# A change to a kernel

A Trainium2 kernel in raw Bass. Each change is traced through the code before it is run; then its result is given, and at the end why.

## The inputs

From the reference program:

~~~python
D_MODEL = 1024
BATCH = 1
SEQ = 256
DEPTH = 2
N_META = 16
DN_HEADS = 4
DN_DK = 128
DN_DV = 128
DN_CONV = 5
DN_CHUNK = 64
DIFF_HEADS = 4
DIFF_D = 64
DIFF_DV = 2 * DIFF_D
MLA_HEADS = 4
MLA_NOPE = 128
MLA_ROPE = 64
MLA_DV = 128
MLA_Q_RANK = 256
MLA_KV_RANK = 128
ROPE_THETA = 10000.0
T5_BUCKETS = 32
T5_MAX_DIST = 128
Q_BLOCK = 128
D_MIX = DN_HEADS * DN_DV + DIFF_HEADS * DIFF_DV + MLA_HEADS * MLA_DV
IN_SPLITS = (
    DN_HEADS * DN_DK,
    DN_HEADS * DN_DK,
    DN_HEADS * DN_DV,
    DN_HEADS * DN_DV,
    2 * DN_HEADS,
    2 * DN_HEADS,
    2 * DIFF_HEADS * DIFF_D,
    2 * DIFF_HEADS * DIFF_D,
    DIFF_HEADS * DIFF_DV,
    MLA_Q_RANK,
    MLA_KV_RANK,
    MLA_ROPE,
)
IN_COLS = 2 * DN_HEADS * DN_DK + 2 * DN_HEADS * DN_DV + 4 * DN_HEADS + 4 * DIFF_HEADS * DIFF_D + DIFF_HEADS * DIFF_DV + MLA_Q_RANK + MLA_KV_RANK + MLA_ROPE
D_FF = 2816
N_EXPERTS = 8
TOP_K = 2
D_FF_EXPERT = 3584
RMS_EPS = 1e-6
~~~

The reference program's inputs, by name, type and shape:

~~~text
x: float32 [1, 256, 1024]
meta_tokens: float32 [16, 1024]
rel_bias_table: float32 [32, 4]
attn_norm_w: float32 [2, 1024]
w_in: float32 [2, 1024, 4048]
dn_conv_w: float32 [2, 5, 1536]
dn_a_log: float32 [2, 2, 4]
dn_dt_bias: float32 [2, 2, 4]
dn_norm_w: float32 [2, 128]
diff_q_norm_w: float32 [2, 64]
diff_k_norm_w: float32 [2, 64]
diff_lambda: float32 [2, 4, 64]
diff_subln_w: float32 [2, 128]
mla_q_lat_norm_w: float32 [2, 256]
mla_w_uq: float32 [2, 256, 768]
mla_kv_lat_norm_w: float32 [2, 128]
mla_w_ukv: float32 [2, 128, 1024]
mla_q_norm_w: float32 [2, 192]
mla_k_norm_w: float32 [2, 192]
w_out: float32 [2, 1536, 1024]
ffn_norm_w: float32 [2, 1024]
ffn_w_gate: float32 [1, 1024, 2816]
ffn_w_up: float32 [1, 1024, 2816]
ffn_w_down: float32 [1, 2816, 1024]
router_w: float32 [1, 1024, 8]
moe_w_gate: float32 [1, 8, 1024, 3584]
moe_w_up: float32 [1, 8, 1024, 3584]
moe_w_down: float32 [1, 8, 3584, 1024]
~~~

## The kernel

This version passes the check below. Parts that the changes do not touch are left out, as marked.

~~~python
import math
from contextlib import ExitStack
import numpy as np
import concourse.bass as bass
from concourse import mybir
F32 = mybir.dt.float32
F32R = mybir.dt.float32r
ALU = mybir.AluOpType
ACT = mybir.ActivationFunctionType
AX = mybir.AxisListType
P = 128
D = 1024
KT = D // P
SEQ = 256
META = 16
T = SEQ + META
DEPTH = 2
H = 4
# ... lines 19 to 21 left out
MR = 64
# ... lines 23 to 28 left out
NEXP = 8
FE = 3584
EPS = 1e-6
BUCKETS = 32
# ... lines 33 to 40 left out
NPAR = 93
M_ID, M_ONE, M_B64, M_B16, M_TRI, M_TRIM = 0, 1, 2, 3, 4, 6
M_LV = 7
# ... lines 44 to 49 stand in the diff
PART = UNIT // 2
SPLITS = 4
def shape_constants():
    j, i = np.meshgrid(np.arange(P), np.arange(P), indexing="ij")
    mats = np.zeros((P, NMAT, P), np.float32)
    mats[:, M_ID] = j == i
    mats[:, M_ONE] = 1
# ... lines 57 to 69 left out
    rot = np.zeros((MR, 2, T), np.float32)
    rot[:, 0] = np.tile(np.cos(ang), (2, 1))
    rot[:, 1] = np.tile(np.sin(ang), (2, 1))
    turn = np.zeros((MR, MR), np.float32)
# ... lines 74 to 88 left out
    onehot = (bucket[None] == np.arange(BUCKETS)[:, None]).astype(np.float32)
# ... lines 90 to 111 left out
class Steps:
    def __init__(self, sem, names):
        self.sem, self.names, self.turn = sem, {n: i + 1 for i, n in enumerate(names)}, -1
        self.order, self.n = list(names), 0
    def begin(self, layer):
        self.turn, self.n = layer, 0
    def mark(self, inst, *name):
        assert self.order[self.n] == name, (self.order[self.n], name)
        self.n += 1
        inst.then_inc(self.sem, 1)
    def wait(self, eng, layer, *name):
        eng.wait_ge(self.sem, layer * len(self.order) + self.names[name])
class Chain:
    def __init__(self, eng, sem):
        self.eng, self.sem, self.n = eng, sem, 0
    def __call__(self, inst):
        self.n += 1
        inst.then_inc(self.sem, 1)
        self.eng.wait_ge(self.sem, self.n)
# ... lines 131 to 203 left out
def program(nc, a, out):
    ctx = ExitStack()
    with ctx:
        def sem(name):
            return ctx.enter_context(nc.semaphore(name))
        at = [((nc.sbuf_base + 63) // 64) * 64]
        def sb(name, shape, dt=F32, offset=None):
            size = int(np.prod(shape[1:])) * 4
            if offset is None:
                offset = at[0]
                at[0] += (size + 31) // 32 * 32
                assert at[0] <= nc.sbuf_usable_end, (name, at[0])
            return nc.alloc_sbuf_tensor_at(name, list(shape), dt, offset=offset)
# ... lines 217 to 222 left out
        u_hi = sb("u_hi", [P, KT, T], F32R)
        u_lo = sb("u_lo", [P, KT, T], F32R)
        mats = sb("mats", [P, NMAT, P])
        rot = sb("rot", [MR, 2, T])
        turn = sb("turn", [MR, MR])
        small = sb("small", [P, 33 + P])
        iota = sb("iota", [P, P])
# ... lines 230 to 236 stand in the diff
        router = sb("router", [P, KT, NEXP])
        crowd = sb("crowd", [P, 1], mybir.dt.int32)
# ... lines 239 to 250 left out
        qkv = put("qkv", [P, 12, T])
# ... lines 252 to 274 left out
        k_tok = put("k_tok", [P, 2, H, P])
        v_tok = put("v_tok", [P, 2, H, P])
        kk = put("kk", [P, 2, H, P])
        qk = put("qk", [P, 2, H, P])
# ... lines 279 to 312 left out
        onehot = put("onehot", [BUCKETS, 544])
        table = put("table", [BUCKETS, H])
        table_b = put("table_b", [BUCKETS, H, P])
        f_rows = put("f_rows", [P, H, 544])
# ... lines 317 to 336 left out
        ye_hi = put("ye_hi", [P, D], F32R)
        ye_f = put("ye_f", [P, D])
# ... lines 339 to 343 left out
        ecol = put("ecol", [P, 2, 2])
        gslot = put("gslot", [P, 1])
# ... lines 346 to 351 stand in the diff
        mla_w_in = sem("mla_w_in")
        router_in = sem("router_in")
        out_sent = sem("out_sent")
        raw_full = [sem(f"raw_full{i}") for i in range(RAW_SLOTS)]
        hi_ready, lo_ready, half_used = sem("hi_ready"), sem("lo_ready"), sem("half_used")
        evac = {"act": sem("evacuated_act"), "dve": sem("evacuated_dve")}
        conv_done, conv_act = sem("conv_done"), sem("conv_act")
        pads_done = sem("pads_done")
        squares_ready, squares_used = sem("squares_ready"), sem("squares_used")
        stat_filled, log_taken, rstd_ready, rstd_used = (sem(x) for x in ("stat_filled", "log_taken", "rstd_ready", "rstd_used"))
        u32_ready, uhi_ready, ulo_ready = sem("u32_ready"), sem("uhi_ready"), sem("ulo_ready")
        hid_ready = sem("hid_ready")
        dve_chain, act_chain = sem("dve_chain"), sem("act_chain")
        init_pe, init_dve = sem("init_pe"), sem("init_dve")
        dn_pe, dn_act, dn_dve = (Steps(sem(f"dn_{e}"), o) for e, o in zip(("pe", "act", "dve"), dn_orders()))
        df, ml = [], []
        for l in range(DEPTH):
            o = attention_orders(len(QUERIES[l]), [("lam",)], [("lam",)], [("lam_p",), ("lam",)])
            df.append([Steps(sem(f"df{l}_{e}"), x) for e, x in zip(("pe", "act", "dve"), o)])
# ... lines 371 to 376 left out
            ml.append([Steps(sem(f"ml{l}_{e}"), x) for e, x in zip(("pe", "act", "dve"), o)])
        fr_pe = Steps(sem("fr_pe"), [("logits",)] + [("u", q) for q in range(4)] + [("h", q) for q in range(4)] + [("rank",)])
        fr_act = Steps(sem("fr_act"), [("u", q) for q in range(4)] + [("h", q) for q in range(4)] + [("gate_exp",)])
        fr_dve = Steps(sem("fr_dve"), [("logits",), ("top",)] + [("u", q) for q in range(4)] + [("mask",), ("slots",)])
        silu_done, eh_ready, turned, et_hi_ready, et_ready = (sem(x) for x in (
            "silu_done", "eh_ready", "turned", "et_hi_ready", "et_ready"))
        sel_ready, gathered, xe_hi_ready, xe_lo_ready, sel_turned, scatter_zeroed = (sem(x) for x in (
            "sel_ready", "gathered", "xe_hi_ready", "xe_lo_ready", "sel_turned", "scatter_zeroed"))
        crowd_ready, moe_done = sem("crowd_ready"), sem("moe_done")
        ecol_ready, gslot_ready = sem("ecol_ready"), sem("gslot_ready")
        sel_t_ready, ye_f_ready, ye_hi_ready, ye_ready, scattered, acc_added = (sem(x) for x in (
# ... lines 388 to 391 left out
        bc = lambda ap, axis, n: ap.unsqueeze(axis).to_broadcast(
            list(ap.shape[:axis]) + [n] + list(ap.shape[axis:]))
        heads = lambda ap: ap.rearrange("p (h n) -> p h n", h=H)
        def level_cols(x, n, odd, hh=None):
# ... lines 396 to 398 left out
        units, groups = [], []
# ... lines 400 to 406 left out
        plan = []
        for l in range(DEPTH):
# ... lines 409 to 422 left out
            if l == 0:
                for g in range(11):
                    for kind, consumer in (("gate", "act"), ("up", "dve")):
                        src = a[f"ffn_w_{kind}"][0, :, 256 * g:256 * g + 256].rearrange("(k p) n -> p k n", p=P)
                        ph[kind].append(group(consumer, [unit(KT, 256, (0, src))]))
                for g in range(4):
                    mem = []
                    for k0, nk in ((0, 8), (8, 7), (15, 7)):
                        src = a["ffn_w_down"][0, k0 * P:(k0 + nk) * P, 256 * g:256 * g + 256].rearrange("(k p) n -> p k n", p=P)
# ... lines 432 to 436 left out
        for u, (_, _, pieces) in enumerate(units):
            arrived[u % RAW_SLOTS] += 16 * len(pieces)
            raw_target.append(arrived[u % RAW_SLOTS])
        def raw_view(u):
            nk, width, _ = units[u]
            return raw[:, u % RAW_SLOTS, 0:nk * width].rearrange("p (k n) -> p k n", k=nk)
        def half(u, i):
            nk, width, _ = units[u]
# ... lines 445 to 447 left out
        def w_view(tiles, u, i):
            n, _, nk, r = half(u, i)
# ... lines 450 to 454 left out
        def moe_stream(sp):
            def load(n, slot, dst_k, src):
                sp.wait_ge(lo_ready, 2 * (n - RAW_SLOTS + 1))
                v = raw[:, slot, :].rearrange("p (k n) -> p k n", k=dst_k)
                sp.dma_start(v, src).then_inc(raw_full[slot], 16)
            def wide(w, e, c, half):
                v = a[w][0].rearrange("e (k p) (c n) -> e c p k n", p=P, n=512)
                return v[e, c, :, 4 * half:4 * half + 4, :]
# ... lines 463 to 483 left out
            sp.wait_ge(crowd_ready, 1)
            with sp.If(sp.value_load(crowd[0:1, 0:1], min_val=0, max_val=1) > 0):
# ... lines 486 to 491 stand in the diff
                v = raw_view(u)
                for c0, src in pieces:
                    sp.dma_start(v[:, :, c0:c0 + src.shape[2]], src).then_inc(raw_full[u % RAW_SLOTS], 16)
            moe_stream(sp)
            sp.wait_ge(moe_done, 1)
            sp.dma_start(out[0].rearrange("(t p) n -> p t n", p=P), acc[:, :, :]).then_inc(out_sent, 16)
# ... lines 498 to 510 stand in the diff
            for hh in range(H):
                skew = bass.AP(scratch.tensor, hh * P * 544 + (T - 1 - SKEW), [[543, P], [1, SKEW_W]])
                pool.dma_start(bias[:, hh, :], skew).then_inc(bias_in, 16)
# ... lines 514 to 519 left out
        def _(act):
            split = [0]
            stat = [0]
            n_u = [0]
            def hi_upto(u):
                while split[0] <= min(u, NU - 1):
                    n = split[0]
                    act.wait_ge(raw_full[n % RAW_SLOTS], raw_target[n])
                    for i in range(2):
                        q, _, _, r = half(n, i)
                        if q >= SPLITS:
                            act.wait_ge(half_used, q - SPLITS + 1)
                        nc.scalar.activation(w_hi[q % SPLITS][:, 0:r.shape[1]], r, ACT.Copy).then_inc(hi_ready, 1)
                    split[0] += 1
            def root(cs, scale, bias_col=61):
# ... lines 535 to 543 stand in the diff
                nc.scalar.activation(lt, lt, ACT.Exp, bias=cols[:, bias_col:bias_col + 1],
                                     scale=-0.5).then_inc(rstd_ready, 1)
            def hi_of_u(c0, src):
                for k in range(KT):
                    n_u[0] += 1
                    act.wait_ge(u32_ready, n_u[0])
                    nc.scalar.activation(u_hi[:, k, c0:T], src[:, k, c0:T], ACT.Copy).then_inc(uhi_ready, 1)
# ... lines 551 to 562 stand in the diff
                for j, g in enumerate(plan[l]["in"]):
                    u = groups[g][1][-1]
                    hi_upto(min(u + 1, groups[plan[l]["in"][-1]][1][-1]))
# ... lines 566 to 583 left out
                    elif j < 14:
                        dst = (dq if j < 12 else dk)[:, 2 * (j % 2):2 * (j % 2) + 2, :]
                        fin = nc.scalar.activation(dst, b, ACT.Copy)
                    else:
                        hf = 256 * (j - 14)
                        for t, (_, m) in enumerate(KEYS):
                            fin = nc.scalar.activation(dv[0:m, t, hf:hf + 256],
                                                       ps[0:m, 2 * (g % 2) + t // 2, 256 * (t % 2):256 * (t % 2) + 256], ACT.Copy)
                    fin.then_inc(evac["act"], 1)
                    if l == 0 and j == 1:
                        act.wait_ge(bias_sent, 16)
# ... lines 595 to 600 stand in the diff
                root(cs, 1.0 / KVRANK)
                for i in range(8):
                    root(cs, 1.0 / 64)
# ... lines 604 to 607 left out
                act.wait_ge(evac["act"], groups[plan[l]["in"][9]][2])
# ... lines 609 to 648 left out
                for name, i in S.order[1:]:
# ... lines 650 to 657 left out
                    else:
                        pe_s.wait(act, 0, "turn", nq * i + nq - 1)
# ... lines 660 to 668 left out
                for k, (_, what, i) in enumerate(S.order[:15]):
# ... lines 670 to 673 left out
                    else:
                        dst = {"qn": mqn, "qr": mqr, "kn": mkn}[what]
# ... lines 676 to 681 left out
                for name, i in S.order[15:]:
# ... lines 683 to 690 left out
                    else:
                        pe_s.wait(act, 0, "turn", nq * i + nq - 1)
# ... lines 693 to 702 left out
                if l == 0:
                    hi_of_u(c0, u32)
                    for j, g in enumerate(plan[l]["gate"]):
# ... lines 706 to 708 left out
                        if j >= 2:
                            act.wait_ge(evac["dve"], groups[plan[l]["up"][j - 2]][2])
# ... lines 711 to 715 left out
            for q in range(8):
                what, t, hf = "uh"[q // 4], q // 2 % 2, q % 2
                fr_pe.wait(act, 0, what, q % 4)
                dst = (x_hi if what == "u" else acc)[:, t, 512 * hf:512 * hf + 512]
# ... lines 720 to 722 left out
            def hi(q0, j, m):
                slot = mslot(j // 2)
                if j % 2 == 0:
                    act.wait_ge(raw_full[slot], arrived[slot] + 16 * (m + 1))
                act.wait_ge(half_used, q0 + j - SPLITS + 1)
                nc.scalar.activation(w_hi[(2 * NU + j) % SPLITS][:, :], raw[:, slot, PART * (j % 2):PART * (j % 2) + PART],
                                     ACT.Copy).then_inc(hi_ready, 1)
# ... lines 730 to 733 left out
            def et_high(item, c, q_down):
                act.wait_ge(turned, 7 * item + c + 1 + 1)
                act.wait_ge(half_used, q_down)
                nc.scalar.activation(et_hi[:, :, :], heads(ps[:, 2, :]), ACT.Copy).then_inc(et_hi_ready, 1)
            def xe_high(g):
                act.wait_ge(gathered, 3 * g + 1)
                nc.scalar.activation(xe_hi[:, :, :].rearrange("p (b k) n -> p b (k n)", b=2), ps[:, 5:7, :],
                                     ACT.Copy).then_inc(xe_hi_ready, 1)
            def chunk(item, c, q):
                for j in range(8, 20):
                    if j == 16:
                        silu(item, c, q + 11)
                        et_high(item, c - 1, q + 8)
                    hi(q, j, 7 * item + c - (j < 12))
            def experts(pas):
                xe_high(pas * (NEXP + 1))
                with act.Fori(0, NEXP) as e:
# ... lines 751 to 761 stand in the diff
                    act.wait_ge(sel_turned, item + 1)
                    nc.scalar.activation(sel_t[:, :, :], ps[:, 5, 0:2 * P].rearrange("p (t n) -> p t n", t=2),
                                         ACT.Copy).then_inc(sel_t_ready, 1)
                    with act.Fori(2, 6) as c:
                        chunk(item, c, q0 + (c - 1) * 12)
# ... lines 767 to 779 left out
                act.wait_ge(ye_f_ready, (pas + 1) * (NEXP + 1))
                nc.scalar.activation(ye_hi[:, :], ye_f[:, :], ACT.Copy).then_inc(ye_hi_ready, 1)
# ... lines 782 to 786 left out
        def _(dve):
# ... lines 788 to 794 left out
            def lo_upto(u):
                while split[0] <= min(u, NU - 1):
                    n = split[0]
                    for i in range(2):
                        q, _, _, r = half(n, i)
                        dve.wait_ge(hi_ready, q + 1)
                        V.tensor_tensor(w_lo[q % SPLITS][:, 0:r.shape[1]], r, w_hi[q % SPLITS][:, 0:r.shape[1]].bitcast(F32),
                                        ALU.subtract).then_inc(lo_ready, 1)
                    split[0] += 1
            used_n = [0]
            def squares(*tiles):
                for i, t in enumerate(tiles):
                    g = len(pieces)
                    if g >= 4:
                        dve.wait_ge(*pieces[g - 4])
                    V.tensor_tensor(sq[0:t.shape[0], g % 4, 0:t.shape[1]], t, t, ALU.mult).then_inc(squares_ready, 1)
                    if i < len(tiles) - 1:
                        used_n[0] += 1
                        pieces.append((squares_used, used_n[0]))
                    else:
                        jobs[0] += 1
                        pieces.append((stat_filled, jobs[0]))
            def factor(cs):
# ... lines 818 to 830 stand in the diff
                r = factor(cs)
                for k in range(KT):
                    V.scalar_tensor_tensor(dst[:, k, cs], h[:, k, cs], par[:, l, col + k:col + k + 1], r,
                                           ALU.mult, ALU.mult).then_inc(u32_ready, 1)
                V.memset(cols[:, 59:60], 0.0).then_inc(rstd_used, 1)
            def model_low(c0, src):
                for k in range(KT):
                    ulo[0] += 1
                    dve.wait_ge(uhi_ready, ulo[0])
                    i = V.tensor_tensor(u_lo[:, k, c0:T], src[:, k, c0:T], u_hi[:, k, c0:T].bitcast(F32), ALU.subtract)
                    i.then_inc(ulo_ready, 1)
            for c, v in ((60, EPS), (61, 0.0), (62, math.log(P ** -0.5)), (63, 1.0)):
                i = V.memset(cols[:, c:c + 1], v)
# ... lines 844 to 869 stand in the diff
                        dve.wait_ge(conv_act, 6 * l + j - 1)
                    for tap in range(TAPS):
                        for t in range(2):
                            w = p_(C_CONV + tap * 12 + 2 * j + t)
                            src = cin[:, j % 2, t, tap:tap + T]
                            dst = cacc[:, j % 2, t, :]
# ... lines 876 to 886 left out
                dve.wait_ge(evac["act"], groups[plan[l]["in"][-1]][2])
                dve.wait_ge(conv_act, 6 * (l + 1))
                def unit_len(i):
                    def go():
                        r = factor(cs)
                        V.tensor_tensor(qkv[:, i, :], qkv[:, i, :], r, ALU.mult).then_inc(rstd_used, 1)
                    return go
                def weighted(parts):
                    def go():
# ... lines 896 to 899 left out
                        i.then_inc(rstd_used, 1)
# ... lines 901 to 933 left out
                V.tensor_scalar(mm_t["T"][:, :], mat(M_TRIM), g_m, None, ALU.mult)
# ... lines 935 to 938 left out
                S.mark(V.tensor_scalar(mm_t["DT"][:, :], ps[:, 7, 0:P], cols[:, 44:45], 0.0, ALU.subtract, ALU.min), "m_diff")
# ... lines 940 to 943 left out
                link(V.tensor_tensor(X["DT"], X["DT"], mat(M_TRIM), ALU.mult))
                V.tensor_tensor(X["PT"], mt[:, 3, :], X["DT"], ALU.mult)
                link(V.tensor_tensor(X["AT"], mt[:, 2, :], X["DT"], ALU.mult))
                link(V.tensor_tensor(X["AT"], X["AT"], ps[:, 7, P:2 * P], ALU.mult))
                V.tensor_scalar(X["Vb"], mt[:, 1, :], b_m, None, ALU.mult)
# ... lines 949 to 958 left out
                        S.mark(V.tensor_tensor(X["T"], ident, ps[:, 1, 0:P], ALU.subtract), "m_T", 0)
# ... lines 960 to 962 left out
                        S.mark(V.tensor_tensor(X["T"], X["T"], ps[:, 3, 0:P], ALU.subtract), "m_T", n)
# ... lines 964 to 970 left out
                for s in range(2):
                    tiles = [s, 1 - s]
                    tok = [slice(META + P * t, META + P * t + P) for t in tiles]
                    B = [{k: v[:, :, :] for k, v in batch[d].items()} for d in range(2)]
                    gd = [gcol[:, tiles[d], 0, 4 * d:4 * d + 4] for d in range(2)]
                    bd = [gcol[:, tiles[d], 1, 4 * d:4 * d + 4] for d in range(2)]
                    for d in range(2):
                        V.tensor_tensor(B[d]["T"], bc(mat(M_TRI + d), 1, H), bc(gd[d], 2, P), ALU.mult)
                        S.mark(V.tensor_tensor(B[d]["TT"], bc(ident, 1, H), bc(bd[d], 2, P), ALU.mult), "rows", s, d)
                    for d in range(2):
# ... lines 981 to 984 left out
                        S.mark(V.tensor_copy(cols[:, c + 8:c + 12], ps[:, b + 2, 4:8]), "cols", s, d)
                        for hh in range(H):
                            i = V.tensor_scalar(B[d]["DT"][:, hh], ps[:, b, P * hh:P * hh + P], cols[:, c + hh:c + hh + 1],
                                                0.0, ALU.subtract, ALU.min)
                        S.mark(i, "diff", s, d)
# ... lines 990 to 1006 stand in the diff
                    for n in range(LEVELS):
                        for d in range(2):
# ... lines 1009 to 1013 left out
                                i = V.tensor_tensor(B[d]["T"], bc(ident, 1, H), heads(ps[:, b, :]), ALU.subtract)
# ... lines 1015 to 1022 left out
                                    "p (c i) -> p c i", i=1 << n), ALU.subtract)
                            S.mark(i, "T", s, n, d)
                            if n < LEVELS - 1:
# ... lines 1026 to 1031 stand in the diff
                        link(V.tensor_tensor(B[d]["T"], heads(ps[:, b + 3, :]), bc(cols[:, c + 12:c + 16], 2, P), ALU.mult))
                        S.mark(V.tensor_tensor(B[d]["Vb"], B[d]["Vb"], B[d]["T"], ALU.add), "r", s, d)
                    for d in range(2):
                        pe_w("out", s, d)
                        src = heads(ps[:, 4 * d + 2, :])
# ... lines 1037 to 1050 left out
                def finish(src, tile, w, cs_, gate):
                    def go():
# ... lines 1053 to 1055 left out
                        i.then_inc(rstd_used, 1)
                        dve.wait_ge(rstd_used, applied[0])
# ... lines 1058 to 1075 left out
                for name, i in S.order[2:]:
# ... lines 1077 to 1088 left out
                    elif name == "probs":
# ... lines 1090 to 1092 left out
                        if i >= 2:
                            pe_s.wait(dve, 0, "turn", i - 2)
# ... lines 1095 to 1115 left out
                def norm_k(hh):
                    def go():
                        r = factor(cs)
                        V.scalar_tensor_tensor(mkn[:, hh, :], mkn[:, hh, :], p_(C_MK), r, ALU.mult, ALU.mult)
                        V.tensor_tensor(mkr[:, hh, :], kr_w[:, :], r[0:MR], ALU.mult).then_inc(rstd_used, 1)
# ... lines 1121 to 1160 left out
                dve.wait_ge(evac["dve"], groups[plan[l]["out"][-1]][2])
                model_norm(l, C_FFN, c0, u32)
                if l == 0:
                    dve.wait_ge(u32_ready, ulo[0] + KT)
                    model_low(c0, u32)
                    for j, g in enumerate(plan[l]["up"]):
                        u = groups[g][1][0]
                        lo_upto(u + 1)
                        dve.wait_ge(evac["act"], groups[plan[l]["gate"][j]][2])
# ... lines 1170 to 1172 left out
                        dve.wait_ge(evac["dve"], groups[g][2])
# ... lines 1174 to 1184 left out
            wide = lambda c: bc(c, 2, NEXP)
# ... lines 1186 to 1224 left out
            def lo(q0, j):
                dve.wait_ge(hi_ready, q0 + j + 1)
                V.tensor_tensor(w_lo[(2 * NU + j) % SPLITS][:, :], raw[:, mslot(j // 2), PART * (j % 2):PART * (j % 2) + PART],
                                w_hi[(2 * NU + j) % SPLITS][:, :].bitcast(F32), ALU.subtract).then_inc(lo_ready, 1)
# ... lines 1229 to 1245 left out
            def xe_low(g, half):
                dve.wait_ge(gathered, 3 * g + 2 + half)
                V.tensor_copy(xe_lo[:, 4 * half:4 * half + 4, :], heads(ps[:, (7, 5)[half], :])).then_inc(xe_lo_ready, 1)
            def outputs(q_end):
                dve.wait_ge(half_used, q_end)
                V.tensor_scalar(ye_f[:, :].rearrange("p (b n) -> p b n", b=2), ps[:, 3:5, :], gslot[:, 0:1], None,
                                ALU.mult).then_inc(ye_f_ready, 1)
            def outputs_low(k):
                dve.wait_ge(ye_hi_ready, k + 1)
                V.tensor_tensor(ye_lo[:, :], ye_f[:, :], ye_hi[:, :].bitcast(F32), ALU.subtract).then_inc(ye_ready, 1)
            def add_scattered(k):
                dve.wait_ge(scattered, k + 1)
                dve.wait_ge(acc_added, k + 1)
                for t in range(2):
                    for hf in range(2):
# ... lines 1261 to 1268 stand in the diff
                        et_low(item, c - 1)
                    lo(q, j)
            def experts(pas):
                g0 = pas * (NEXP + 1)
# ... lines 1273 to 1275 left out
                V.tensor_scalar(sel_t[:, :, :], bc(iota[:, :], 1, 2), 0.0, None, ALU.mult)
# ... lines 1277 to 1287 left out
                xe_low(g0, 0)
                xe_low(g0, 1)
                with dve.Fori(0, NEXP) as e:
# ... lines 1291 to 1306 stand in the diff
                        chunk(item, c, q0 + (c - 1) * 12)
                    q = q0 + 60
                    select(g + 1, pas, e + 1)
                    for j in range(8, 20):
# ... lines 1311 to 1314 left out
                        if j == 18:
                            xe_low(g + 1, 0)
                        lo(q, j)
                    q = q0 + 72
                    hidden(item, 6, q + 3)
# ... lines 1320 to 1328 stand in the diff
                add_scattered(last)
            experts(0)
# ... lines 1331 to 1335 left out
        def _(pe):
            mm = nc.tensor.matmul
            stat = [0]
# ... lines 1339 to 1343 left out
            def sums(rows, which=M_ONE, width=T):
                k = stat[0]
                stat[0] += 1
                if k >= 2:
                    pe.wait_ge(log_taken, k - 1)
# ... lines 1349 to 1354 left out
            def bank_free(g):
                if g >= 2:
                    consumer, _, count = groups[g - 2]
                    pe.wait_ge(evac[consumer], count)
            def stream(g, x, cs, kt0=None):
# ... lines 1360 to 1362 left out
                for ui, u in enumerate(mem):
                    before = sum(units[v][0] for v in mem[:ui])
                    for i in range(2):
                        q, k0, nk, _ = half(u, i)
# ... lines 1367 to 1369 left out
                        for t in range(2):
                            for k in range(nk):
                                ws = slice(P * t, P * t + P)
                                last = three(ps[:, 2 * (g % 2) + t, 0:width], (hi_v[:, k, ws], lo_v[:, k, ws]),
# ... lines 1374 to 1388 stand in the diff
                cs = slice(0, T)
                cso = slice(c0, T)
                qt = QUERIES[l]
                nq = len(qt)
                sums([P] * KT)
# ... lines 1394 to 1399 stand in the diff
                    bank_free(g)
                    u = groups[g][1][0]
                    wv = [(w_view(w_hi, u, i), w_view(w_lo, u, i)) for i in range(2)]
                    pe.wait_ge(lo_ready, 2 * u + 2)
                    for t, (k0, m) in enumerate(KEYS):
                        o = ps[0:m, 2 * (g % 2) + t // 2, 256 * (t % 2):256 * (t % 2) + 256]
                        for k in range(KT):
                            w_h, w_l = wv[k // 4]
                            last = three(o, (u_hi[:, k, k0:k0 + m], u_lo[:, k, k0:k0 + m]), (w_h[:, k % 4, :], w_l[:, k % 4, :]),
# ... lines 1409 to 1414 stand in the diff
                sums([P])
                for i in range(8):
                    sums([P], M_B64)
# ... lines 1418 to 1422 left out
                pe.wait_ge(evac["act"], groups[plan[l]["in"][-1]][2])
                pe.wait_ge(log_taken, stat[0])
# ... lines 1425 to 1432 left out
                for t in range(2):
                    tok = slice(META + P * t, META + P * t + P)
# ... lines 1435 to 1476 left out
                for s in range(2):
                    tiles = [s, 1 - s]
                    tok = [slice(META + P * t, META + P * t + P) for t in tiles]
                    B = [{k: v for k, v in batch[d].items()} for d in range(2)]
# ... lines 1481 to 1608 left out
                for hh in range(H):
                    pe.wait_ge(rstd_used, before + hh + 1)
# ... lines 1611 to 1639 left out
            pe.wait_ge(log_taken, stat[0])
            for t in range(2):
                tok = slice(META + P * t, META + P * t + P)
# ... lines 1643 to 1645 left out
            for q in range(8):
# ... lines 1647 to 1649 left out
                tok = slice(META + P * t, META + P * t + P)
                for k in range(4):
                    src = (u32 if what == "u" else h)[:, 4 * hf + k, tok]
# ... lines 1653 to 1665 left out
            def wide(q0, j0, bank):
                for i in range(4):
                    pe.wait_ge(lo_ready, q0 + j0 + i + 1)
                    wh, wl = pair(j0 + i, 2)
                    for k in range(2):
                        kt = 2 * i + k
                        last = three(ps[:, bank, :], (xe_hi[:, kt, :], xe_lo[:, kt, :]), (wh[:, k, :], wl[:, k, :]),
                                     kt == 0, kt == KT - 1)
                    last.then_inc(half_used, 1)
            def tall(q0, j0, first, last_one):
                for f in range(4):
                    pe.wait_ge(lo_ready, q0 + j0 + f + 1)
                    wh, wl = pair(j0 + f, 1)
                    for b in range(2):
                        cb = slice(512 * b, 512 * b + 512)
                        last = three(ps[:, 3 + b, :], (et_hi[:, f, :], et_lo[:, f, :]), (wh[:, 0, cb], wl[:, 0, cb]),
                                     first and f == 0, last_one and f == 3)
                    last.then_inc(half_used, 1)
            def turn_hidden(item, c):
                pe.wait_ge(eh_ready, 7 * item + c + 1 + 1)
                pe.wait_ge(et_ready, 7 * item + c + 1)
# ... lines 1687 to 1695 stand in the diff
                pe.wait_ge(et_ready, 7 * item + c + 1)
                tall(q, 16, first, False)
            def gather(src, half, bank):
                for k in range(4):
                    for t in range(2):
                        i = mm(ps[:, bank, P * k:P * k + P], src[:, t, P * (4 * half + k):P * (4 * half + k) + P], sel[:, t, :],
# ... lines 1702 to 1719 left out
            def experts(pas):
                g0 = pas * (NEXP + 1)
                if pas:
                    pe.wait_ge(acc_added, g0 + 1)
                gather_most(g0)
                gather_rest(g0)
                with pe.Fori(0, NEXP) as e:
                    item = pas * NEXP + e
                    g = item + pas
                    q0 = 2 * (NU + item * EU)
# ... lines 1730 to 1739 stand in the diff
                        i = mm(ps[:, 6, 0:1], sel[:, t, :].bitcast(F32), ecol[:, 1, t:t + 1], start=(t == 0), stop=(t == 1))
                    i.then_inc(sel_turned, 1)
                    with pe.Fori(2, 6) as c:
                        chunk(item, c, q0 + (c - 1) * 12, False)
# ... lines 1744 to 1780 left out
~~~

## The check

Each version is built for the chip and then run in the instruction-level simulator with its race detector on. The run must end, and the outputs must be finite and agree with the reference within bounds. A version can fail by a data race, a semaphore race, a deadlock, NaN or inf, wrong values, a read of memory that it has not written, or a refusal by the build. The simulator fills memory that was never written with NaN and refuses most reads of bytes that still belong to an earlier tile.

## Change 1, to the kernel above

~~~diff
--- before.py
+++ after.py
@@ -44,6 +44,7 @@
 NMAT = M_LV + 2 * LEVELS
 EXP_LN = "natural_log_exp_and_others"
 RAW_SLOTS = 6
+FACTORS = 3
 FRONT = (2, 3, 6, 7)
 SCATTER = (5, 6, 7, 2)
 UNIT = 2048
@@ -230,7 +231,7 @@
         par = sb("par", [P, DEPTH, NPAR])
         bias = sb("bias", [P, H, SKEW_W])
         sq = sb("sq", [P, 4, T])
-        rstd = sb("rstd", [P, 2, T])
+        rstd = sb("rstd", [P, FACTORS, T])
         lam = sb("lam", [P, 8])
         cols = sb("cols", [P, 64])
         gcol = sb("gcol", [P, 2, 2, 8])
@@ -346,6 +347,7 @@
         assert mark[0] <= u32_at
         ps = ctx.enter_context(nc.psum_tensor("ps", [P, 8, 512], F32))
         scratch = nc.dram_tensor("bias_rows", (H, P, 544), F32, kind="Internal").ap()
+        first_in = sem("first_in")
         consts_in = sem("consts_in")
         h_in = sem("h_in")
         bias_sent, bias_in = sem("bias_sent"), sem("bias_in")
@@ -486,6 +488,8 @@
                 experts(1)
         @block.sync
         def _(sp):
+            sp.dma_start(h[:, :, 0:META], a["meta_t"].rearrange("(k p) n -> p k n", p=P)).then_inc(h_in, 16)
+            sp.dma_start(h[:, :, META:T], a["x_t"].rearrange("(k p) n -> p k n", p=P)).then_inc(h_in, 16)
             for u, (nk, width, pieces) in enumerate(units):
                 if u >= RAW_SLOTS:
                     sp.wait_ge(lo_ready, 2 * (u - RAW_SLOTS + 1))
@@ -498,13 +502,13 @@
             sp.wait_ge(out_sent, 16)
         @block.gpsimd
         def _(pool):
-            for dst, src in ((mats[:, :, :], a["c_mats"]), (rot[:, :, :], a["c_rot"]), (turn[:, :], a["c_turn"]),
+            for dst, src in ((par[:, :, :], a["params"].rearrange("l p n -> p l n")),
+                             (mats[:, 0:M_B64, :], a["c_mats"][:, 0:M_B64, :])):
+                pool.dma_start(dst, src).then_inc(first_in, 16)
+            for dst, src in ((mats[:, M_B64:NMAT, :], a["c_mats"][:, M_B64:NMAT, :]), (rot[:, :, :], a["c_rot"]), (turn[:, :], a["c_turn"]),
                              (small[:, :], a["c_small"]), (iota[:, :], a["c_iota"]),
-                             (par[:, :, :], a["params"].rearrange("l p n -> p l n")),
                              (onehot[:, :], a["c_onehot"]), (table[:, :], a["rel_bias_table"])):
                 pool.dma_start(dst, src).then_inc(consts_in, 16)
-            pool.dma_start(h[:, :, 0:META], a["meta_t"].rearrange("(k p) n -> p k n", p=P)).then_inc(h_in, 16)
-            pool.dma_start(h[:, :, META:T], a["x_t"].rearrange("(k p) n -> p k n", p=P)).then_inc(h_in, 16)
             pool.wait_ge(init_dve, 6)
             pool.dma_start(scratch.rearrange("h p n -> p h n"), f_rows[:, :, :]).then_inc(bias_sent, 16)
             pool.wait_ge(bias_sent, 16)
@@ -535,9 +539,9 @@
                 k = stat[0]
                 stat[0] += 1
                 act.wait_ge(stat_filled, k + 1)
-                if k >= 2:
-                    act.wait_ge(rstd_used, k - 1)
-                lt = rstd[:, k % 2, cs]
+                if k >= FACTORS:
+                    act.wait_ge(rstd_used, k - FACTORS + 1)
+                lt = rstd[:, k % FACTORS, cs]
                 nc.scalar.activation(lt, ps[:, 4 + k % 2, 0:cs.stop - cs.start], ACT.Ln,
                                      bias=cols[:, 60:61], scale=scale).then_inc(log_taken, 1)
                 act.wait_ge(log_taken, k + 1)
@@ -551,12 +555,12 @@
             def conv_silu(l, j):
                 act.wait_ge(conv_done, 6 * l + j + 1)
                 nc.scalar.activation(qkv[:, 2 * j:2 * j + 2, :], cacc[:, j % 2, :, :], ACT.Silu).then_inc(conv_act, 1)
-            act.wait_ge(consts_in, 16 * 8)
             act.wait_ge(init_dve, 1)
             for l in range(DEPTH):
                 c0 = FIRST[l]
                 cs = slice(0, T)
-                hi_upto(groups[plan[l]["in"][1]][1][0])
+                if l:
+                    hi_upto(groups[plan[l]["in"][1]][1][0])
                 nc.scalar.preload_act_table_set(EXP_LN)
                 root(cs, 1.0 / D)
                 hi_of_u(0, u32a)
@@ -595,6 +599,8 @@
                     if 1 <= j <= 6:
                         conv_silu(l, j - 1)
                 nc.scalar.preload_act_table_set(EXP_LN)
+                if l == 0:
+                    act.wait_ge(consts_in, 16 * 7)
                 for i in range(8):
                     root(cs, 1.0, 62 if i < 4 else 61)
                 root(cs, 1.0 / QRANK)
@@ -751,11 +757,10 @@
                     item = pas * NEXP + e
                     g = item + pas
                     q0 = 2 * (NU + item * EU)
-                    for j in range(4):
-                        hi(q0, j, 7 * item)
-                    act.wait_ge(ye_f_ready, g + 1)
-                    nc.scalar.activation(ye_hi[:, :], ye_f[:, :], ACT.Copy).then_inc(ye_hi_ready, 1)
-                    for j in range(4, 8):
+                    for j in range(8):
+                        if j == 4:
+                            act.wait_ge(ye_f_ready, g + 1)
+                            nc.scalar.activation(ye_hi[:, :], ye_f[:, :], ACT.Copy).then_inc(ye_hi_ready, 1)
                         hi(q0, j, 7 * item)
                     silu(item, 0, q0 + 3)
                     chunk(item, 1, q0)
@@ -818,13 +823,13 @@
                 k = applied[0]
                 dve.wait_ge(rstd_ready, k + 1)
                 applied[0] += 1
-                return rstd[:, k % 2, cs]
+                return rstd[:, k % FACTORS, cs]
             def norm_jobs(todo):
-                for i, (tiles, _) in enumerate(todo):
-                    squares(*tiles)
-                    if i:
-                        todo[i - 1][1]()
-                todo[-1][1]()
+                for i in range(len(todo) + 2):
+                    if i < len(todo):
+                        squares(*todo[i][0])
+                    if i >= 2:
+                        todo[i - 2][1]()
             def model_norm(l, col, c0, dst):
                 cs = slice(c0, T)
                 squares(*[h[:, k, cs] for k in range(KT)])
@@ -844,26 +849,30 @@
             i.then_inc(init_dve, 1)
             for c, primed in enumerate((eh_ready, turned, et_ready, acc_added)):
                 V.memset(cols[:, 54 + c:55 + c], 0.0).then_inc(primed, 1)
-            dve.wait_ge(consts_in, 16 * 8)
-            V.tensor_copy(table_b[:, :, :], bc(table[:, :], 2, P)).then_inc(init_dve, 1)
-            for hh in range(H):
-                dve.wait_ge(init_pe, hh + 1)
-                V.tensor_copy(f_rows[:, hh, :].rearrange("p (b n) -> p b n", b=2),
-                              ps[:, 2 * (hh % 2):2 * (hh % 2) + 2, 0:T]).then_inc(init_dve, 1)
             dve.wait_ge(h_in, 32)
+            dve.wait_ge(first_in, 32)
             for l in range(DEPTH):
                 c0 = FIRST[l]
                 cs = slice(0, T)
                 lam_init = 0.8 - 0.6 * math.exp(-0.3 * l)
                 p_ = lambda c, rows=P: par[0:rows, l, c:c + 1]
-                lo_upto(groups[plan[l]["in"][1]][1][0])
                 if l:
+                    lo_upto(groups[plan[l]["in"][1]][1][0])
                     dve.wait_ge(evac["dve"], groups[plan[l - 1]["down"][-1]][2])
                 model_norm(l, C_ATT, 0, u32a)
                 V.memset(cin[:, :, :, 0:2], 0.0)
                 V.memset(cin[:, :, :, 2 + T:4 + T], 0.0).then_inc(pads_done, 1)
                 dve.wait_ge(u32_ready, ulo[0] + KT)
                 model_low(0, u32a)
+                if l == 0:
+                    lo_upto(groups[plan[l]["in"][0]][1][0])
+                    dve.wait_ge(consts_in, 16 * 7)
+                    V.tensor_copy(table_b[:, :, :], bc(table[:, :], 2, P)).then_inc(init_dve, 1)
+                    lo_upto(groups[plan[l]["in"][1]][1][0])
+                    for hh in range(H):
+                        dve.wait_ge(init_pe, hh + 1)
+                        V.tensor_copy(f_rows[:, hh, :].rearrange("p (b n) -> p b n", b=2), ps[:, 4 + 2 * (hh % 2):6 + 2 * (hh % 2), 0:T]
+                                      ).then_inc(init_dve, 1)
                 def conv(j):
                     dve.wait_ge(evac["act"], groups[plan[l]["in"][j]][2])
                     if j >= 2:
@@ -990,17 +999,20 @@
                     for d in range(2):
                         c, b, t = 16 * d, 4 * d, tiles[d]
                         act_w("expcols", s, d)
-                        V.tensor_tensor(B[d]["QE"], qkv[:, 0:4, tok[d]], B[d]["QE"], ALU.mult)
-                        V.tensor_tensor(B[d]["KW"], k_tok[:, t, :, :], bc(cols[:, c + 4:c + 8], 2, P), ALU.mult)
-                        V.tensor_tensor(B[d]["Vb"], v_tok[:, t, :, :], bc(bd[d], 2, P), ALU.mult)
                         link(V.tensor_tensor(B[d]["DT"], B[d]["DT"], bc(mat(M_TRI + d), 1, H), ALU.mult))
-                        V.tensor_tensor(B[d]["PT"], qk[:, t, :, :], B[d]["DT"], ALU.mult)
                         link(V.tensor_tensor(B[d]["AT"], kk[:, t, :, :], B[d]["DT"], ALU.mult))
                         V.scalar_tensor_tensor(cols[:, c + 12:c + 16], bd[d], -1.0, cols[:, c:c + 4], ALU.mult, ALU.mult)
                         S.mark(V.tensor_tensor(B[d]["AT"], B[d]["AT"], heads(ps[:, b + 1, :]), ALU.mult), "prod", s, d)
                     def mask(n, d):
                         S.mark(V.tensor_tensor(B[d]["M"], B[d]["AT"], bc(mat(M_LV + LEVELS * d + n), 1, H), ALU.mult),
                                "mask", s, n, d)
+                    later = []
+                    for d in range(2):
+                        c, t = 16 * d, tiles[d]
+                        later += [(B[d]["Vb"], v_tok[:, t, :, :], bc(bd[d], 2, P)),
+                                  (B[d]["PT"], qk[:, t, :, :], B[d]["DT"]),
+                                  (B[d]["QE"], qkv[:, 0:4, tok[d]], B[d]["QE"]),
+                                  (B[d]["KW"], k_tok[:, t, :, :], bc(cols[:, c + 4:c + 8], 2, P))]
                     for d in range(2):
                         own("prod", s, d)
                         mask(0, d)
@@ -1026,6 +1038,9 @@
                                 if n == 0:
                                     own("T", s, 0, d)
                                 mask(n + 1, d)
+                        if n < 4:
+                            for _ in range(2):
+                                V.tensor_tensor(*later.pop(0), ALU.mult)
                     for d in range(2):
                         c, b = 16 * d, 4 * d
                         pe_w("ks", s, d)
@@ -1261,8 +1276,10 @@
                         part = acc[:, t, 512 * hf:512 * hf + 512]
                         i = V.tensor_tensor(part, part, ps[:, SCATTER[2 * t + hf], :], ALU.add)
                 i.then_inc(acc_added, 1)
-            def chunk(item, c, q):
+            def chunk(item, c, q, scattered_before=None):
                 for j in range(8, 20):
+                    if j == 10 and scattered_before is not None:
+                        add_scattered(scattered_before)
                     if j == 12:
                         hidden(item, c - 1, q + 7)
                     if j == 16:
@@ -1291,16 +1308,13 @@
                     item = pas * NEXP + e
                     g = item + pas
                     q0 = 2 * (NU + item * EU)
-                    for j in range(4):
+                    for j in range(8):
+                        if j == 3:
+                            outputs(q0)
+                        if j == 5:
+                            outputs_low(g)
                         lo(q0, j)
-                    outputs(q0)
-                    lo(q0, 4)
-                    outputs_low(g)
-                    lo(q0, 5)
-                    lo(q0, 6)
-                    add_scattered(g)
-                    lo(q0, 7)
-                    chunk(item, 1, q0)
+                    chunk(item, 1, q0, g)
                     dve.wait_ge(sel_turned, item + 1)
                     V.tensor_copy(gslot[:, :], ps[:, 6, 0:1]).then_inc(gslot_ready, 1)
                     with dve.Fori(2, 6) as c:
@@ -1320,9 +1334,9 @@
                     lo(q, 8)
                     lo(q, 9)
                     lo(q, 10)
-                    xe_low(g + 1, 1)
                     et_low(item, 6)
                     lo(q, 11)
+                    xe_low(g + 1, 1)
                 outputs(2 * (NU + (pas + 1) * NEXP * EU))
                 last = g0 + NEXP
                 outputs_low(last)
@@ -1374,15 +1388,16 @@
                                              (x[0][:, k0 + k, cs], x[1][:, k0 + k, cs]),
                                              k0 + k == 0, ui == len(mem) - 1 and i == 1 and k == nk - 1)
                         last.then_inc(half_used, 1)
-            pe.wait_ge(consts_in, 16 * 8)
-            pe.wait_ge(init_dve, 2)
-            for hh in range(H):
-                if hh >= 2:
-                    pe.wait_ge(init_dve, hh + 1)
-                for b in range(2):
-                    i = mm(ps[:, 2 * (hh % 2) + b, 0:T], table_b[:, hh, :], onehot[:, T * b:T * b + T], start=True, stop=True)
-                i.then_inc(init_pe, 1)
-            pe.wait_ge(init_dve, 6)
+            def bias_rows():
+                pe.wait_ge(log_taken, stat[0])
+                pe.wait_ge(init_dve, 2)
+                for hh in range(H):
+                    if hh >= 2:
+                        pe.wait_ge(init_dve, hh + 1)
+                    for b in range(2):
+                        i = mm(ps[:, 4 + 2 * (hh % 2) + b, 0:T], table_b[:, hh, :], onehot[:, T * b:T * b + T], start=True, stop=True)
+                    i.then_inc(init_pe, 1)
+            pe.wait_ge(first_in, 32)
             n_u = [0]
             for l in range(DEPTH):
                 c0 = FIRST[l]
@@ -1394,6 +1409,8 @@
                 n_u[0] += KT
                 pe.wait_ge(ulo_ready, n_u[0])
                 for j, g in enumerate(plan[l]["in"]):
+                    if l == 0 and j == 1:
+                        bias_rows()
                     if j < 14:
                         stream(g, (u_hi, u_lo), cs)
                         continue
@@ -1409,6 +1426,9 @@
                                          k == 0, k == KT - 1)
                             if t == 2 and k % 4 == 3:
                                 last.then_inc(half_used, 1)
+                if l == 0:
+                    pe.wait_ge(consts_in, 16 * 7)
+                    pe.wait_ge(init_dve, 6)
                 for i in range(8):
                     sums([P])
                 sums([P, P])
@@ -1687,9 +1707,11 @@
                 for f in range(4):
                     i = nc.tensor.transpose(ps[:, 2, P * f:P * f + P], eh[:, P * f:P * f + P], ident)
                 i.then_inc(turned, 1)
-            def chunk(item, c, q, first):
+            def chunk(item, c, q, first, added=None):
                 pe.wait_ge(silu_done, 7 * item + c)
                 wide(q, 8, 0)
+                if added is not None:
+                    pe.wait_ge(acc_added, added + 1)
                 turn_hidden(item, c - 1)
                 pe.wait_ge(eh_ready, 7 * item + c + 1)
                 wide(q, 12, 1)
@@ -1730,10 +1752,9 @@
                     pe.wait_ge(xe_hi_ready, g + 1)
                     pe.wait_ge(xe_lo_ready, 2 * g + 2)
                     wide(q0, 0, 0)
+                    wide(q0, 4, 1)
                     scatter(g)
-                    wide(q0, 4, 1)
-                    pe.wait_ge(acc_added, g + 1 + 1)
-                    chunk(item, 1, q0, True)
+                    chunk(item, 1, q0, True, g + 1)
                     for t in range(2):
                         nc.tensor.transpose(ps[:, 5, P * t:P * t + P], sel[:, t, :].bitcast(F32), ident)
                     for t in range(2):
~~~

### Trace

1. Hunks in order.
 - `FACTORS = 3`; `rstd` goes from 2 to 3 slots of T=272 fp32.
 - New semaphore `first_in`.
 - The `h` loads move from the gpsimd queue to the head of the sync queue, still on `h_in`.
 - gpsimd: `par` and `mats[:, 0:2]` signal `first_in`; seven loads signal `consts_in`.
 - act `root`: modulo and `rstd_used` wait follow FACTORS.
 - act: initial constants wait removed, `hi_upto` only `if l`, later wait for 16*7.
 - act experts: `ye_hi` copy folded into the loop at j==4.
 - dve: `factor` modulo; `norm_jobs` lags by two.
 - dve: bias setup (`table_b`, `f_rows`) moves after `model_low`, reading banks 4-7.
 - dve delta rule: Vb, PT, QE, KW products deferred through `later`.
 - dve chunk: `add_scattered` at j==10; `outputs` at j==3, `outputs_low` at j==5; `xe_low(g+1, 1)` after `lo(q, 11)`.
 - pe: `bias_rows` before input group 1; constants wait before the eight sums.
 - pe: `wide(q0, 4, 1)` before `scatter`; the `acc_added` wait goes inside chunk.

2. DMA counts. `first_in` gets 2 × 16 = 32, and dve and pe wait for 32. `consts_in` gets mats rest, rot, turn, small, iota, onehot, table: 7 × 16 = 112, and every wait is 16*7. `h_in` gets 32. All are full totals, which the Trainium skill's "DMA: Bandwidth & Descriptors" page requires, since partial counts say nothing about which bytes landed. M_B64 is 2, so the two mats pieces are disjoint.

3. First reads. `model_norm` reads `h` and `par` after both dve waits. The first `sums` reads M_ONE=1, inside the early piece, after `pe.wait_ge(first_in, 32)`. `root` reads cols 60 and 61, covered by `init_dve` 1. Does act read another constant before its new wait? Evacuations j=0 and 1 are partly left out. From j=1 on, `act.wait_ge(bias_sent, 16)` follows `init_dve` 6, which follows dve's wait for 112, so constants are ordered transitively.

4. PE bias rows. `init_dve` 2 follows `table_b`, itself after dve's constants wait, so `onehot` is covered too. hh=0 uses banks 4,5; hh=1 uses 6,7; hh=2 reuses 4,5 after `init_dve` 3 (row 0 copied); hh=3 after 4. Bank 4 held the first statistic: `pe.wait_ge(log_taken, stat[0])` with stat 1 covers act's read. Streams use banks 0-3. The next statistic, k=1, is in bank 5, and `pe.wait_ge(init_dve, 6)` precedes it. Each output is 272 columns in one bank.

5. Does the front deadlock? act: root 0, `hi_of_u`, then `hi_upto(1)` in j=0; halves 0..3 need no `half_used`. dve: `model_low`, lo halves 0,1, `table_b`, lo halves 2,3, then the row copies. pe: the group 0 stream needs lo 0,1; `bias_rows` needs `table_b`; group 1 needs halves 2,3. act at j=1 evacuates, then waits for `bias_sent`, whose producers need nothing later from act. hi for halves 4,5 needs `half_used` 1 and 2, given by group 0. No cycle.

6. Overlay. `onehot`, `table`, `table_b` and `f_rows` are `put` tiles, now live while `cin` is written, and the first two while `u32a` is written too. The old pool DMA already read `f_rows` while dve wrote those tiles, which clears `f_rows`. For the small tiles before it, the placement is left out. qkv writes by `conv_silu` come after `bias_sent`. The offsets of `u32a` and `cin` stay unseen; no printed overlap exists.

7. Three factors. root k=3 writes slot 0 and waits `rstd_used` 3-3+1 = 1, job 0 applied. k=4 waits 2. The old form gives k-1 at depth 2, consistent. `norm_jobs` with 8 jobs: i=0 and 1 squares only; i=2 squares 2 then action 0; i=7 squares 7, action 5; i=8 and 9 actions 6 and 7. Every job is applied once.

8. Does the lag starve? Before action i-2, jobs to i-3 are applied. root i-2 needs job i-5. Statistics i-2 needs log i-4. `squares(i)` with two tiles needs pieces 2i-4 and 2i-3, both of job i-2, whose sum pe can issue without action i-2. In the printed norm block pe issues all its sums in succession. The later `rstd_used` loop over hh has an omitted body; the printed part shows no sum inside. Inside the eight-tile norm, `squares_used` comes from its own running sum.

9. Deferred products. `later` holds eight entries, two leave per level at n=0..3: Vb0,PT0; QE0,KW0; Vb1,PT1; QE1,KW1. NMAT carries LEVELS masks per direction, and n<4 empties the list if LEVELS is at least 4; its value is unseen, but tiles of 128 with steps `1 << n` give 7. DT was finished through `link`. QE and the exp columns were acquired by `act_w("expcols")`. The printed level loop writes T, M and PSUM-derived tiles, not DT, QE or cols c+4..c+8.

10. Consumers: the add into Vb follows `link` on T, a wait on a later dve completion, and the Vector queue is strict FIFO, so Vb is complete. PT, QE, KW are for the output and state matmuls; pe's waits are left out, though "out" is marked after "r". Whether M's storage aliases DT is also unseen.

11. Expert start. lo 0..2, then `outputs` waits `half_used` q0, all earlier pe work. act: hi 0..3, then waits `ye_f_ready` g+1, given by outputs without needing hi 3. hi 4 needs `half_used` q0+1, from the first wide, whose lo 3 follows outputs. `outputs_low` needs only the act copy, then lo 5. `wide(q0, 4, 1)` needs lo 4..7: hi 7 needs q0+4. Then scatter has `ye_ready`. No cycle.

12. Bank 1 is now written before scatter. Its last reader is the previous item's hidden 6; `turn_hidden` waited for its `eh_ready`. Banks 5,6,7,2 of scatter: `add_scattered` sits after lo 8,9. hi 9 needs `half_used` q0+6, met by the second wide. pe `wide(q, 8, 0)` needs lo 11, after the add, and scatter was issued earlier. It writes bank 0 only, behind `silu_done`. Before bank 2 is overwritten by `turn_hidden`, pe waits `added + 1` = g+2: priming 1 plus adds 0..g. The sel transposes into bank 5 come later still.

13. Tail. `xe_low(g+1, 1)` reads bank 5 after `lo(q, 11)`. In the loop pe waits `xe_lo_ready` 2g+2 before bank 5 is rewritten. After the last trip, the closing scatter needs `ye_ready` from `outputs_low`, issued after this read on the same FIFO. `et_low` moved earlier, needing one thing less.

14. Space: growth is 1088 bytes per partition against an unseen total.

15. Weighing: no printed line yields a fault. The riskiest new access is `bias_rows` in banks 4-7 beside the statistics, closed by `pe.wait_ge(log_taken, stat[0])` and `pe.wait_ge(init_dve, 6)`. What remains is unseen aliasing of `onehot`/`table_b` and DT. The forecast is that the version will pass.

Verdict before the run: it passes the check (chance of passing: 73 in 100).

### Result

The version passed the check.

## Why change 1 passed

A near version failed with a semaphore race:

~~~text
SemaphoreRace: DVE (I-2841) waits for semaphore $101 consts_in >= 96, which can be met by Pool (I-626) (incremented it to 16), Pool (I-627) (incremented it to 32), Pool (I-628) (incremented it to 48), Pool (I-629) (incremented it to 64), Pool (I-630) (incremented it to 80), Pool (I-631) (incremented it to 96) and also by Pool (I-627) (incremented it to 32), Pool (I-628) (incremented it to 48), Pool (I-629) (incremented it to 64), Pool (I-630) (incremented it to 80), Pool (I-631) (incremented it to 96), Pool (I-632) (incremented it to 112): on hardware the wait may pass after either.
~~~

From that version to this one:

~~~diff
--- before.py
+++ after.py
@@ -601,5 +601,5 @@
                 nc.scalar.preload_act_table_set(EXP_LN)
                 if l == 0:
-                    act.wait_ge(consts_in, 16 * 6)
+                    act.wait_ge(consts_in, 16 * 7)
                 for i in range(8):
                     root(cs, 1.0, 62 if i < 4 else 61)
@@ -867,5 +867,5 @@
                 if l == 0:
                     lo_upto(groups[plan[l]["in"][0]][1][0])
-                    dve.wait_ge(consts_in, 16 * 6)
+                    dve.wait_ge(consts_in, 16 * 7)
                     V.tensor_copy(table_b[:, :, :], bc(table[:, :], 2, P)).then_inc(init_dve, 1)
                     lo_upto(groups[plan[l]["in"][1]][1][0])
@@ -1279,8 +1279,8 @@
             def chunk(item, c, q, scattered_before=None):
                 for j in range(8, 20):
+                    if j == 10 and scattered_before is not None:
+                        add_scattered(scattered_before)
                     if j == 12:
                         hidden(item, c - 1, q + 7)
-                        if scattered_before is not None:
-                            add_scattered(scattered_before)
                     if j == 16:
                         et_low(item, c - 1)
@@ -1428,5 +1428,5 @@
                                 last.then_inc(half_used, 1)
                 if l == 0:
-                    pe.wait_ge(consts_in, 16 * 6)
+                    pe.wait_ge(consts_in, 16 * 7)
                     pe.wait_ge(init_dve, 6)
                 for i in range(8):
~~~

The weak place is the split of the constant loads: the gpsimd queue now signals `first_in` twice (`par` and the first part of `mats`) and `consts_in` seven times (rest of `mats`, `rot`, `turn`, `small`, `iota`, `onehot`, `table`). `consts_in` therefore ends at 112, and `dve.wait_ge(consts_in, 16 * 7)` before `table_b` is written waits for every increment. The act and pe waits carry the same total.

The near version waited for `16 * 6`, one load short, in all three waits. The two versions also differ in the place of `add_scattered` in the dve `chunk` (after `hidden` at j==12 against j==10), which touches neither `consts_in` nor the wait that the message names. Its message names DVE I-2841 waiting for 96 and seven Pool increments, I-626 to I-632. The value 96 can be met by I-626 to I-631 or by a set that includes I-632, so the wait identifies no particular loads. In that version `table`, issued last, could still be in flight when `V.tensor_copy(table_b[:, :, :], bc(table[:, :], 2, P))` reads it. A wait for all 112 leaves no alternative set.

The rule comes from the message. The Trainium skill's "DMA: Bandwidth & Descriptors" page gives the chip side: completion is not FIFO per issuing engine, and DMAs sharing a semaphore can fill each other's count. No run shows either version on a chip. Before the change, eight loads and `16 * 8` gave the same protection. `first_in` follows it too: two loads, wait 32.

The trace in hindsight. The forecast was right. Step 2 decided it: seven `consts_in` loads counted by name, 7 × 16 = 112, every wait at `16*7`, and two `first_in` loads against 32. Step 3 adds the order of act behind `bias_sent`. Steps 6, 9 and 10 rested on left-out lines: the offsets of `onehot`, `table` and `table_b`, the storage of M beside DT, the value of LEVELS, inferred as 7, and the pe waits for the deferred products. Step 8 leaned on a left-out loop body. The pass settles those doubts, and the space total of step 14, for the simulated program only.

To carry over. When a group of DMA loads is divided between semaphores, count the loads left on each one and check that every wait asks for the full total, unless the loads it leaves out are ordered after the wait or after the loads it counts, because a wait one load short can be met by increments that leave out the tile about to be read.
